# A change to a kernel

A Trainium2 kernel in raw Bass. Each change is traced through the code before it is run; then its result is given, and at the end why.

## The inputs

From the reference program:

~~~python
D_MODEL = 1024
BATCH = 1
SEQ = 1024
DEPTH = 1
N_MIXERS = 4
EPS = 1e-6
LN_EPS = 1e-5
CHUNK = 128
D_FF = 4 * D_MODEL
GM_WIDTH = 2 * D_MODEL
GM_GROUPS = 8
GM_GDIM = GM_WIDTH // GM_GROUPS
S5_WIDTH = D_MODEL
S5_GROUP = 16
S5_GROUPS = S5_WIDTH // S5_GROUP
S5_STATE = 64
S5_DT_MIN = 1e-3
S5_DT_MAX = 1e-1
RET_HEADS = max(4, D_MODEL // 256)
RET_DK = D_MODEL // RET_HEADS
RET_DV = 2 * RET_DK
RET_QD = RET_HEADS * RET_DK
RET_VD = RET_HEADS * RET_DV
ROPE_BASE = 10000.0
SC_WIDTH = D_MODEL
CONV_WIDTH = 3
kernel_name = "interleaved_hybrid_gmlp_s5_retnet_shortconv"
~~~

The reference program's inputs, by name, type and shape:

~~~text
x: float32 [1, 1024, 1024]
norm1_g: float32 [1, 1024]
norm2_g: float32 [1, 1024]
mlp_w1: float32 [1, 1024, 4096]
mlp_w2: float32 [1, 4096, 1024]
final_g: float32 [1024]
a_w_in: float32 [1, 1024, 4096]
a_ln_g: float32 [1, 2048]
a_ws: float32 [1, 8, 128, 128]
a_bs: float32 [1, 8, 128]
a_w_out: float32 [1, 2048, 1024]
b_w_in: float32 [0, 1024, 1024]
b_log_dt: float32 [0, 64]
b_a_re: float32 [0, 64, 64]
b_a_im: float32 [0, 64, 64]
b_b_re: float32 [0, 64, 64, 16]
b_b_im: float32 [0, 64, 64, 16]
b_c_re: float32 [0, 64, 16, 64]
b_c_im: float32 [0, 64, 16, 64]
b_d: float32 [0, 1024]
b_w_glu: float32 [0, 1024, 2048]
c_w_in: float32 [0, 1024, 6144]
c_gn_g: float32 [0, 2048]
c_w_out: float32 [0, 2048, 1024]
d_w_in: float32 [0, 1024, 3072]
d_conv_w: float32 [0, 3, 1, 1024]
d_w_out: float32 [0, 1024, 1024]
~~~

## The kernel

This version passes the check below. Parts that the changes do not touch are left out, as marked.

~~~python
from contextlib import ExitStack
import concourse.bass as bass
from concourse import mybir
F32 = mybir.dt.float32
F32R = mybir.dt.float32r
ALU = mybir.AluOpType
ACT = mybir.ActivationFunctionType
P = 128
T = 1024
D = 1024
W = 2 * D
F = 4 * D
GROUPS = 8
NB = 512
MT = T // P
KT = D // P
JT = W // P
BANKS = 8
QT = NB // P
# ... lines 20 to 24 left out
S_SINGLE = ["a11", "a12", "s2", "s1", "s3", "s4", "a22"]
S_DOUBLE = ["a11", "s1", "s2", "s4", "s3", "a12", "a22"]
COMBOS = ["a12", "s2", "s1", "s3", "s4", "a22"]
STEPPED = {0: ["a11", "a12", "s2", "s1"], 4: ["a11", "a12", "s2", "s1", "s3", "s4", "a22"]}
REGIONS = ["a11", "a12", "a22", "s2", "s3", "s4", "s1"]
# ... lines 30 to 67 left out
def trunk(nc, x, norm1_g, norm2_g, mlp_w1, mlp_w2, final_g, a_w_in, a_ln_g, a_ws, a_bs, a_w_out, out):
    x_v = x.rearrange("a (m p) d -> p (a m) d", p=P)
# ... lines 70 to 75 left out
    with ExitStack() as ctx:
        def at(name, shape, offset, dt=F32):
            return nc.alloc_sbuf_tensor_at(name, shape, dt, offset=offset)
        def sem(name):
            return ctx.enter_context(nc.semaphore(name))
        BASE = 4224
        REGION = 16384
        HALF = 8192
# ... lines 84 to 86 left out
        v0_at = ring_at + 2 * HALF
        small_at = v0_at + HALF
        def region(name):
            return BASE + REGION * REGIONS.index(name)
        high = {s: at(f"{s}_high", [P, QT, NB], region(s), F32R) for s in REGIONS}
        low = {s: at(f"{s}_low", [P, QT, NB], region(s) + HALF, F32R) for s in REGIONS}
        raw_a11 = at("raw_a11", [P, QT, NB], region("s3"))
        raw_a21 = at("raw_a21", [P, QT, NB], region("s3") + HALF)
        raw_s3 = at("raw_s3", [P, QT, NB], region("s3") + HALF)
        raw_a12 = at("raw_a12", [P, QT, NB], region("s4"))
        raw_s2 = at("raw_s2", [P, QT, NB], region("s4") + HALF)
        raw_s4 = at("raw_s4", [P, QT, NB], region("s4") + HALF)
        raw_s1 = at("raw_s1", [P, QT, NB], region("s1") + HALF)
        raw_a22 = at("raw_a22", [P, QT, NB], region("a22") + HALF)
        raw_of = {"a12": raw_a12, "s2": raw_s2, "s1": raw_s1, "s3": raw_s3, "s4": raw_s4, "a22": raw_a22}
        quad_a11 = at("quad_a11", [P, 4 * QT, P], region("a11"))
        quad_a21 = at("quad_a21", [P, 4 * QT, P], region("a22") + HALF)
        quad_a12 = at("quad_a12", [P, 4 * QT, P], region("s2"))
        quad_a22 = at("quad_a22", [P, 4 * QT, P], region("s1"))
        junk = at("junk", [P, 4, NB], region("s1"))
        junk_low = at("junk_low", [P, 4, NB], region("a22"))
        memory = at("left_and_right", [P, (r_at - BASE) // 2048, NB], BASE)
# ... lines 109 to 111 left out
        quarter = [view(q_at + HALF * i, QT) for i in range(4)]
        pair_b11 = view(region("s2"), 2 * QT)
        pair_b12 = view(region("s3"), 2 * QT)
        pair_b22 = view(region("s4"), 2 * QT)
        pair_t2 = view(region("s1"), 2 * QT)
        left3 = view(region("a22"), QT)
        rows = at("rows", [P, MT, D], r_at)
        block_of = {"c11": rows[:, 0:4, 0:NB], "c12": rows[:, 0:4, NB:], "c21": rows[:, 4:8, 0:NB],
                    "c22": rows[:, 4:8, NB:]}
        ring_high = [at(f"ring_high{e}", [P, NB], ring_at + 4096 * e, F32R) for e in range(4)]
        ring_low = [at(f"ring_low{e}", [P, NB], ring_at + 4096 * e + 2048, F32R) for e in range(4)]
        pair_at = [ring_at, ring_at + HALF, region("a12"), region("a12") + HALF, region("s4")]
        pair_high = [at(f"pair_high{e}", [P, 2, NB], pair_at[e], F32R) for e in range(5)]
# ... lines 125 to 131 stand in the diff
        scratch = at("scratch", [P, 3, NB], small_at + HALF)
        tiny_at = [small_at + HALF + 6144]
        def tiny(name, shape):
            size = 4
            for s in shape[1:]:
                size *= s
            t = at(name, shape, tiny_at[0])
            tiny_at[0] += (size + 31) // 32 * 32
            return t
        ident = tiny("ident", [P, P])
        gains = tiny("gains", [P, KT + JT])
        g2_fours = tiny("g2_fours", [P, 2, QT])
        neg_g2 = tiny("neg_g2", [P, 2, QT])
        g1, ln_g = gains[:, 0:KT], gains[:, KT:]
        table_load = tiny("table_load", [P, 1])
        eps = tiny("eps", [P, 1])
        neg_g1 = tiny("neg_g1", [P, KT])
# ... lines 149 to 158 left out
        def later(name, shape):
# ... lines 160 to 162 left out
            t = at(name, shape, sums_at[0])
# ... lines 164 to 176 left out
        ps = ctx.enter_context(nc.psum_tensor("banks", [P, BANKS, NB], F32))
# ... lines 178 to 190 left out
        def y_quadrant(blk, q):
            return y_dram[BLOCKS.index(blk)].rearrange("(t r) (q c) -> q r t c", r=32, q=4)[q]
        def weight(n, b):
            kb, fb = int(b[1]) - 1, int(b[2]) - 1
            if n < 4:
                c = (W + D * n if n < 2 else D * (n - 2)) + NB * fb
                return w_in_v[:, 4 * kb:4 * kb + 4, c:c + NB]
            kb = 1 - kb
            c = D * (n - 4) + NB * fb
            return w1_fours[:, kb, :, c:c + NB]
        def weight_double(d, h, b):
            kb, fb = int(b[1]) - 1, int(b[2]) - 1
            source, first = (w_out_v, 8 * h) if d == 0 else (w2_v, 16 * (d - 1) + 8 * h)
# ... lines 204 to 210 stand in the diff
        rows_landed = {b: sem(f"rows_landed_{b}") for b in BLOCKS}
# ... lines 212 to 217 stand in the diff
        g2_landed = sem("g2_landed")
        quads_landed = {b: sem(f"quads_landed_{b}") for b in ("a11", "a21", "a12", "a22")}
        pool_quads_landed = {b: sem(f"pool_quads_landed_{b}") for b in ("a21", "a12", "a22")}
        y_turned = sem("y_turned")
        y_scaled = sem("y_scaled")
        g2_negated = sem("g2_negated")
        v_stored = {b: sem(f"v_stored_{b}") for b in BLOCKS}
        y_stored = {b: sem(f"y_stored_{b}") for b in BLOCKS}
        sum_stored = {s: sem(f"sum_stored_{s}") for s in REGIONS}
        out_stored = sem("out_stored")
        last_stored = sem("last_stored")
        unit_begun = sem("unit_begun")
        full = [sem(f"full{b}") for b in range(BANKS)]
        drained = [sem(f"drained{b}") for b in range(BANKS)]
# ... lines 232 to 238 stand in the diff
        t_made = {t: sem(f"t_made_{t}") for t in ("t1", "t2", "t3", "t4")}
        relued = sem("relued")
        p5_added = sem("p5_added")
        acted = sem("acted")
        normed = sem("normed")
        gated = sem("gated")
        s_summed = sem("s_summed")
        ident_zero = sem("ident_zero")
        ident_done = sem("ident_done")
        ws_turned = sem("ws_turned")
        ws_masked = sem("ws_masked")
        gains_negated = sem("gains_negated")
# ... lines 251 to 285 left out
        def left_index(d, half):
            b = left_buffer(d, half)
            if b == 2:
                return (region("a22") - BASE) // 2048
# ... lines 290 to 312 left out
        def result(bank):
            return ps[:, bank, :].rearrange("p (i h) -> p h i", h=2)
        def filled(eng, what, bank):
            eng.wait_ge(full[bank], fill[what, bank] + 1)
        def emptied(eng, what, bank):
            eng.wait_ge(drained[bank], fill[what, bank] + 1)
# ... lines 319 to 321 left out
        def combo_count(n, s, k=3):
            before = ["a11"] + COMBOS
# ... lines 324 to 335 left out
        def _(pe):
            def begin_fill(what, bank):
                fill[what, bank] = fills[bank]
                if fills[bank]:
                    pe.wait_ge(drained[bank], fills[bank])
                fills[bank] += 1
            def products(bank, stat_high, stat_low, mov_high, mov_low, start, stop, begins):
                mov_high, mov_low = walked(mov_high), walked(mov_low)
                first = nc.tensor.matmul(ps[:, bank, :], stat_high, mov_high, start=start, stop=False,
# ... lines 345 to 347 left out
                nc.tensor.matmul(ps[:, bank, :], stat_high, mov_low, start=False, stop=False, skip_group_check=True)
                last = nc.tensor.matmul(ps[:, bank, :], stat_low, mov_high, start=False, stop=stop,
                                        skip_group_check=True)
                if stop:
                    last.then_inc(full[bank], 1)
            def single_unit(n, pos, k):
# ... lines 354 to 361 left out
                for m in range(4):
                    bank = set_of(slot(n, pos))[m]
                    if k == 0:
                        begin_fill(("product", n, pos), bank)
                    c = slice(m * P, (m + 1) * P)
                    starts = pos in CHAIN_START or (pos == 5 and kind(n) == "u")
                    start, stop = k == 0 and starts, k == 3
                    if kind(n) == "v":
                        products(bank, high[s][:, k, c], low[s][:, k, c], ring_high[e][:, :], ring_low[e][:, :],
                                 start, stop, m == 0)
                    else:
                        products(bank, ring_high[e][:, c], ring_low[e][:, c], high[s][:, k, :], low[s][:, k, :],
                                 start, stop, m == 0)
# ... lines 375 to 383 stand in the diff
                                          stop=False, skip_group_check=True)
                    if m == 0:
                        mm.then_inc(unit_begun, 1)
                first_turn(1)
                pe.wait_ge(combo_low, 1)
                for m in range(4):
                    c = slice(m * P, (m + 1) * P)
                    nc.tensor.matmul(ps[:, banks[m], :], rows_low[:, c], walked(ring_high[0][:, :]), start=False,
                                     stop=False, skip_group_check=True)
                pe.wait_ge(low_done, unit(0, 0, 0) + 1)
                for m in range(4):
                    c = slice(m * P, (m + 1) * P)
                    nc.tensor.matmul(ps[:, banks[m], :], rows_high[:, c], walked(ring_low[0][:, :]), start=False,
                                     stop=False, skip_group_check=True)
            def double_unit(d, pos, k):
# ... lines 399 to 401 left out
                for m in range(4):
                    bank = set_of(slot_double(d, pos))[m]
                    if k == 0:
                        begin_fill(("double", d, pos), bank)
# ... lines 406 to 418 left out
                        products(bank, pair_high[e][:, left, c], pair_low[e][:, left, c],
                                 pair_high[e][:, right, :], pair_low[e][:, right, :], False, k == 7, m == 0)
            def mini(n, blk):
                held = rows[:, 4:8, 0:NB] if blk == "c12" else spare
                banks = chain_set(n) if blk == "c21" else other_set(n)
                fb = int(blk[2]) - 1
                pe.wait_ge(normed, norm_count(n, blk, 3))
                for m in range(4):
                    begin_fill(("mini", n, blk), banks[m])
                    g = 4 * (n - 2) + 2 * fb + m // 2
                    for c in range(4):
                        mm = nc.tensor.matmul(ps[:, banks[m], c * P:(c + 1) * P], held[:, c, m * P:(m + 1) * P],
                                              ws_t[:, g, :], start=True, stop=True)
# ... lines 432 to 448 stand in the diff
                pe.wait_ge(x_landed[blk], 16)
                for k in range(4):
                    begin_fill(("turn", 0, blk), banks[k])
                    f = (4 * kb + k) * P
                    for c in range(4):
                        tr = nc.tensor.transpose(ps[:, banks[k], c * P:(c + 1) * P],
                                                 rows[:, 4 * tb + c, f:f + P], ident[:, :])
                    tr.then_inc(full[banks[k]], 1)
            def single(n):
                for pos in range(7):
                    for k in range(4):
                        if n == 0 and pos == 0 and k == 0:
                            first_unit()
                        else:
                            single_unit(n, pos, k)
                        if n == 0 and pos == 0 and k == 0:
                            first_turn(2)
                            first_turn(3)
                        if n == 0 and pos == 0 and k > 0:
                            turn({1: "a12", 2: "a21", 3: "a22"}[k], set_of(1))
                        if pos == 4 and k == 1 and kind(n) == "u":
                            if n == 2:
                                pe.wait_ge(ws_masked, 1)
                            mini(n, "c11")
                        if pos == 0 and k == 2 and n == 3:
                            mini(2, "c21")
                        if pos == 6 and k == 1 and kind(n) == "u":
                            mini(n, "c22")
                if kind(n) == "u":
                    mini(n, "c12")
            def double(d):
                for pos in range(7):
                    for k in range(4 if (d, pos) == (2, 6) else 8):
# ... lines 482 to 493 stand in the diff
            for n in range(4, 8):
                single(n)
            double(1)
            double(2)
            last_units()
        @block.sync
        def _(sp):
            counts = {}
            def load(key, dst, src, signal, name):
                counts[name] = counts.get(name, 0) + 16
                landed[key] = (signal, counts[name])
                sp.dma_start(dst, src).then_inc(signal, 16)
            def load_weight(n, b):
# ... lines 507 to 528 left out
            def left_freed(d, half):
# ... lines 530 to 535 left out
                elif half == 2:
                    n = 3 if d == 0 else 7
                    filled(sp, ("product", n, 6), set_of(slot(n, 6))[3])
# ... lines 539 to 551 left out
            def store_block(n, blk):
# ... lines 553 to 555 left out
                else:
                    store_sum(n, {"c11": "a11", "c22": "a22", "c12": "a12"}[blk], block_of[blk])
# ... lines 558 to 575 left out
            def single(n):
# ... lines 577 to 604 left out
                if n in (3, 7):
                    filled(sp, ("product", n, 2), set_of(slot(n, 2))[3])
# ... lines 607 to 618 left out
                if kind(n) == "u":
                    for bank in other_set(n):
                        filled(sp, ("mini", n, "c11"), bank)
# ... lines 622 to 631 left out
                else:
# ... lines 633 to 635 left out
                    filled(sp, ("product", n, 4), set_of(slot(n, 4))[3])
# ... lines 637 to 644 left out
                else:
                    filled(sp, ("product", n, 5), set_of(slot(n, 5))[3])
# ... lines 647 to 649 left out
                if kind(n) == "u":
                    for bank in other_set(n):
                        filled(sp, ("mini", n, "c22"), bank)
                    load_v(n, "c21")
            def load_rows(d, blk):
                load(("rows", d, blk), block_of[blk],
                     {"c11": x_v[:, 0:4, 0:NB], "c12": x_v[:, 0:4, NB:], "c21": x_v[:, 4:8, 0:NB],
                      "c22": x_v[:, 4:8, NB:]}[blk] if d == 0 else y_of(blk), rows_landed[blk], f"rows_{blk}")
# ... lines 658 to 661 left out
            def double(d):
# ... lines 663 to 665 left out
                if d < 2:
# ... lines 667 to 673 left out
                    sp.wait_ge(sum_stored["a11"], last)
# ... lines 675 to 681 left out
                    if d == 0:
                        for bank in chain_set(3):
                            filled(sp, ("mini", 3, "c21"), bank)
# ... lines 685 to 739 left out
                if d == 0:
                    load_quads("a11", "c12", quad_a11)
# ... lines 742 to 747 left out
                if d == 0:
                    y_final(sp, "c22")
                    move_quads(sp, "a21", "c22", quad_a21, (0, 1))
# ... lines 751 to 754 left out
                if d == 0:
# ... lines 756 to 760 left out
                    sp.wait_ge(pool_quads_landed["a12"], 128)
                    sp.dma_start(y_of("c11"), block_of["c11"]).then_inc(y_stored["c11"], 16)
                    sp.wait_ge(low_done, unit_double(0, 6, 3) + 1)
                    load_sum("t2", "b12")
                    sp.wait_ge(low_done, unit_double(0, 6, 7) + 1)
                    load_weight(4, "b22")
                    y_final(sp, "c21")
                    sp.wait_ge(low_done, unit_double(0, 6, 7) + 1)
                    move_quads(sp, "a22", "c21", quad_a22, (0, 1))
                    sp.wait_ge(quads_landed["a22"], 128)
                    sp.wait_ge(pool_quads_landed["a22"], 128)
                    sp.wait_ge(low_done, unit(4, 0, 3) + 1)
                    load_sum("t3", "b11")
# ... lines 774 to 781 stand in the diff
            load_x("a12", 0, NB, NB)
            load(("b11", 0), quarter[0][:, 2:4, :], weight(0, "b11")[:, 2:4, :], quarter_landed[0], "quarter0")
            load_x("a21", 4, 0, NB)
            load_weight(0, "b21")
            load_x("a22", 4, NB, NB)
            load_weight(0, "b12")
            sp.wait_ge(*landed["b21", 0])
            load_weight(0, "b22")
            for q in range(4):
                sp.dma_start(ws_quads[32 * q:32 * q + 32, :, :], ws_v[:, :, 32 * q:32 * q + 32]).then_inc(ws_landed, 16)
            sp.dma_start(bias[:, :, :].rearrange("p g t -> p (g t)"),
                         a_bs.rearrange("a g t -> a (g t)").to_broadcast([P, GROUPS * P])).then_inc(bias_landed, 16)
            sp.dma_start(g2_fours[:, :, :], norm2_g.rearrange("a (h p j) -> p (a h) j", h=2, j=4)).then_inc(g2_landed, 16)
            for n in range(4):
                single(n)
            double(0)
            for n in range(4, 8):
                single(n)
            double(1)
            double(2)
            for m in range(7):
                sp.wait_ge(o_done, m + 1)
                sp.wait_ge(o_done_b, m + 1)
                sp.dma_start(out_v[:, m], rows[:, m]).then_inc(out_stored, 16)
            sp.wait_ge(o_done, MT)
            sp.dma_start(out_v[:, 7, 0:NB], rows[:, 7, 0:NB]).then_inc(out_stored, 16)
            sp.wait_ge(last_stored, 16)
# ... lines 809 to 816 stand in the diff
                elif pos in (0, 1, 5):
                    act.wait_ge(*landed[["b11", "b21", "", "", "", "b22"][pos], n])
                else:
                    act.wait_ge(t_summed, t_sum(n, {2: 1, 3: 0, 4: 2, 6: 3}[pos]))
            def right_place(n, pos):
                return quarter[places(n)[(RIGHT_PLACE_SUMS if n == 4 else RIGHT_PLACE)[pos]]]
            def split_high(n, pos, k):
                if pos == 7:
                    n, pos = n + 1, 0
                u = unit(n, pos, k)
                if u == 0:
                    act.wait_ge(first_landed, 16)
                elif u == 1:
# ... lines 830 to 834 left out
                elif n == 4 and pos == 0:
                    filled(act, ("double", 0, 6), set_of(slot_double(0, 6))[3])
                elif u >= 4 and k < 3:
                    act.wait_ge(unit_begun, done(u - 4))
                elif u >= 4:
                    before = (n, pos - 1) if pos else (n - 1, 6)
                    filled(act, ("product", *before), set_of(slot(*before))[3])
                nc.scalar.activation(ring_high[k][:, :], right_place(n, pos)[:, k, :], ACT.Copy)\
                  .then_inc(high_done, 1)
            def split_pair_high(d, pos, k):
# ... lines 845 to 857 left out
                if d < 2 and j < 2:
                    filled(act, ("product", last, 1), set_of(slot(last, 1))[3])
                elif d < 2 and j == 2:
                    act.wait_ge(unit_begun, done(u - 5))
                elif d < 2 and j == 3:
                    filled(act, ("product", last, 6), set_of(slot(last, 6))[3])
# ... lines 864 to 867 left out
                else:
                    before = (d, pos - 1) if pos else (d - 1, 6)
                    filled(act, ("double", *before), set_of(slot_double(*before))[3])
# ... lines 871 to 877 left out
            def evict_turned(blk, banks, steps=range(4)):
                dst = {"a11": raw_a11, "a12": raw_a12, "a21": raw_a21, "a22": raw_a22}[blk]
                kb = int(blk[2]) - 1
                for k in steps:
                    f = 4 * kb + k
                    filled(act, ("turn", 0, blk), banks[k])
                    if blk == "a11":
                        act.wait_ge(combo_low, k + 1)
                    nc.scalar.activation(dst[:, k, :], ps[:, banks[k], :], ACT.Copy, scale=g1[:, f:f + 1])\
                      .then_inc(drained[banks[k]], 1)
            def first_high(k):
                filled(act, ("turn", 0, "a11"), 4 + k)
                nc.scalar.activation(high["a11"][:, k, :], ps[:, 4 + k, :], ACT.Copy, scale=g1[:, k:k + 1])\
# ... lines 891 to 897 left out
            def high_a11():
                for k in range(4):
                    act.wait_ge(y_scaled, k + 1)
                    nc.scalar.activation(high["a11"][:, k, :], raw_a11[:, k, :], ACT.Copy).then_inc(combo_high, 1)
            def high_turned(s, steps=range(4)):
                if s == "a12":
                    act.wait_ge(unit_begun, done(unit_double(0, 6, 5)))
                for k in steps:
                    act.wait_ge(y_turned, {"a12": 8, "a22": 12}[s] + k + 1)
                    nc.scalar.activation(high[s][:, k, :], raw_of[s][:, k, :], ACT.Copy,
                                         scale=g2_fours[:, 0, k:k + 1]).then_inc(combo_high, 1)
            def high_step(n, s, k):
                act.wait_ge(combo_sum, combo_sum_count(n, s, k))
                nc.scalar.activation(high[s][:, k, :], raw_of[s][:, k, :], ACT.Copy).then_inc(combo_high, 1)
            def high_combo(n, s):
                if s == "a22":
                    for bank in set_of(1):
                        emptied(act, ("turn", 0, "a22"), bank)
                else:
                    act.wait_ge(combo_sum, combo_sum_count(n, "s1" if (n, s) == (0, "s3") else s))
                nc.scalar.activation(high[s][:, :, :], raw_of[s][:, :, :], ACT.Copy).then_inc(combo_high, 1)
            def snap(n, i, rows_of=range(4)):
# ... lines 920 to 926 left out
                elif n > 2:
                    act.wait_ge(s_summed, s_sum(n - 1, 0))
                    act.wait_ge(sum_stored[["a11", "s4", "s2"][i]], stored(["a11", "s4", "s2"][i], n - 1))
                for m in rows_of:
                    filled(act, ("product", n, pos), banks[m])
                    nc.scalar.activation(halves(block_of[blk][:, m, :]), result(banks[m]), ACT.Copy,
                                         scale=-1.0 if n >= 4 and blk == "c12" else 1.0)\
                      .then_inc(drained[banks[m]], 1)
            def finished(n, blk, m):
                pos = {"c11": 1, "c22": 4, "c12": 5, "c21": 6}[blk]
                bank = set_of(slot(n, pos))[m]
                if blk == "c21":
                    filled(act, ("product", n, pos), bank)
# ... lines 940 to 942 left out
            def activate(n, blk):
# ... lines 944 to 952 left out
                if kind(n) == "v":
                    act.wait_ge(x_inverted, 1)
                    for m in range(4):
                        src = finished(n, blk, m)
                        t = 4 * (int(blk[1]) - 1) + m
                        nc.scalar.activation(halves(block_of[blk][:, m, :]), src, ACT.Gelu_apprx_tanh, scale=x_rstd[:, t:t + 1])\
                          .then_inc(drained[banks[m]] if blk == "c21" else acted, 1)
# ... lines 960 to 969 left out
                for m in range(4):
                    src = finished(n, blk, m)
                    nc.scalar.activation(halves(block_of[blk][:, m, :]), src, ACT.Relu)\
                      .then_inc(drained[banks[m]] if blk == "c21" else relued, 1)
# ... lines 974 to 997 left out
            def high_a12(k):
                emptied(act, ("turn", 0, "a12"), set_of(1)[k])
                nc.scalar.activation(high["a12"][:, k, :], raw_a12[:, k, :], ACT.Copy).then_inc(combo_high, 1)
            def single(n):
                if n == 0:
# ... lines 1003 to 1013 left out
                    evict_turned("a22", set_of(1))
# ... lines 1015 to 1124 left out
                if n == 0:
                    high_combo(0, "a22")
                if n == 4:
                    high_turned("a22")
# ... lines 1129 to 1142 left out
            def double(d):
                for pos in range(7):
# ... lines 1145 to 1148 left out
                    if pos == 5 and d == 2:
                        nc.scalar.activation(table_load[:, :], ident[:, 0:1], ACT.Sqrt)
# ... lines 1151 to 1184 left out
            nc.scalar.activation(table_load[:, :], ident[:, 0:1], ACT.Sqrt)
            def square_x(steps, first, end):
                for m in steps:
                    if (m, first) in ((0, NB), (4, 0)):
                        act.wait_ge(x_landed["a12" if m == 0 else "a21"], 16)
                    if m == 4:
                        act.wait_ge(x_landed["a22"], 16)
# ... lines 1192 to 1200 left out
                    nc.scalar.activation((junk if m < 4 else junk_low)[:, blocks, :], rows[:, m, first:end].rearrange("p (b f) -> p b f", f=NB),
# ... lines 1202 to 1204 left out
            emptied(act, "g1", 7)
# ... lines 1206 to 1209 left out
            evict_turned("a11", set_of(1), (0, 1))
# ... lines 1211 to 1219 left out
            def finish_b(m):
                act.wait_ge(o_multiplied, m + 1)
                act.wait_ge(o_step, 3 if m < 4 else m)
                nc.scalar.activation(rows[:, m, NB:], rows[:, m, NB:], ACT.Copy, scale=o_rstd[:, m:m + 1])\
# ... lines 1224 to 1233 left out
            act.dma_start(out_v[:, 7, NB:], rows[:, 7, NB:]).then_inc(last_stored, 16)
        @block.vector
        def _(dve):
            def raw_rows(k):
                nc.vector.tensor_scalar(raw_a11[:, k, :], ps[:, 4 + k, :], g1[:, k:k + 1], None, ALU.mult)\
                  .then_inc(drained[4 + k], 1)
            def s3_rows(k):
                filled(dve, ("turn", 0, "a21"), 4 + k)
                emptied(dve, ("turn", 0, "a11"), 4 + k)
                dve.wait_ge(gains_negated, 1)
                nc.vector.scalar_tensor_tensor(out=raw_s3[:, k, :], in0=ps[:, 4 + k, :], scalar=neg_g1[:, k:k + 1],
                                               in1=raw_a11[:, k, :], op0=ALU.mult, op1=ALU.add)\
                  .then_inc(drained[4 + k], 1)
            def scale_u(n, blk):
# ... lines 1248 to 1251 left out
                nc.vector.tensor_tensor(block_of[blk], block_of[blk],
                                        scale_b[:, half:half + 1, :].to_broadcast([P, QT, NB]), ALU.mult)\
                  .then_inc(u_scaled, 1)
            def scale_c21(n):
                for bank in other_set(n):
                    filled(dve, ("mini", n, "c12"), bank)
                for m in range(4):
                    bank = chain_set(n)[m]
                    filled(dve, ("product", n, 6), bank)
                    nc.vector.tensor_tensor(halves(block_of["c21"][:, m, :]), result(bank), halves(scale_b[:, 1, :]),
                                            ALU.mult)\
                      .then_inc(drained[bank], 1)
# ... lines 1264 to 1302 left out
            def sum_t_double(d, i, h):
# ... lines 1304 to 1307 left out
                    dve.wait_ge(low_done, unit_double(d, 0, 4 * h + 3) + 1)
                    args = pair_b11[:, c], pair_b12[:, c], pair_b11[:, c]
                elif i == 1:
                    dve.wait_ge(*landed["b22", d, h])
                    dve.wait_ge(t_summed, t_sum_double(d, h))
                    args = pair_t2[:, c], pair_b22[:, c], pair_b11[:, c]
                elif i == 2:
                    dve.wait_ge(t_summed, t_sum_double(d, h))
                    args = pair_b12[:, c], pair_b22[:, c], pair_b12[:, c]
                else:
                    dve.wait_ge(*landed["b21", d, h])
                    dve.wait_ge(low_done, unit_double(d, 2, 4 * h + 3) + 1)
                    args = pair_t2[:, c], pair_b11[:, c], pair_t2[:, c]
# ... lines 1321 to 1327 stand in the diff
                                               in1=high["a11"][:, k, :].bitcast(F32), op0=ALU.mult, op1=ALU.subtract)\
                  .then_inc(combo_low, 1)
            def low_a11(n, k):
                dve.wait_ge(combo_high, high_count(n, "a11", k))
                nc.vector.tensor_tensor(low["a11"][:, k, :], raw_a11[:, k, :], high["a11"][:, k, :].bitcast(F32),
                                        ALU.subtract).then_inc(combo_low, 1)
            def low_turned(s, steps=range(4)):
                for k in steps:
                    dve.wait_ge(combo_high, high_count(4, s, k))
                    nc.vector.scalar_tensor_tensor(out=low[s][:, k, :], in0=raw_of[s][:, k, :],
                                                   scalar=g2_fours[:, 0, k:k + 1],
                                                   in1=high[s][:, k, :].bitcast(F32), op0=ALU.mult, op1=ALU.subtract)\
                      .then_inc(combo_low, 1)
            def low_step(n, s, k):
                dve.wait_ge(combo_high, high_count(n, s, k))
                nc.vector.tensor_tensor(low[s][:, k, :], raw_of[s][:, k, :], high[s][:, k, :].bitcast(F32),
                                        ALU.subtract).then_inc(combo_low, 1)
            def low_combo(n, s):
                dve.wait_ge(combo_high, high_count(n, s))
                nc.vector.tensor_tensor(low[s][:, :, :], raw_of[s][:, :, :], high[s][:, :, :].bitcast(F32),
                                        ALU.subtract).then_inc(combo_low, 1)
            def turn_y(blk, steps=range(4)):
                src, dst = {"a11": (quad_a11, raw_a11), "a21": (quad_a21, raw_a21), "a12": (quad_a12, raw_a12),
                            "a22": (quad_a22, raw_a22)}[blk]
                dve.wait_ge(quads_landed[blk], 64 if blk == "a11" else 128)
                if blk != "a11":
# ... lines 1354 to 1357 left out
            def s2_step(k):
                emptied(dve, ("turn", 0, "a22"), set_of(1)[k])
                emptied(dve, ("turn", 0, "a21"), set_of(1)[k])
# ... lines 1361 to 1370 left out
            def sum_turned(s, steps=range(4)):
                for k in steps:
# ... lines 1373 to 1384 left out
                    nc.vector.scalar_tensor_tensor(out=out[:, k, :], in0=left[:, k, :], scalar=gain[:, k:k + 1],
                                                   in1=right[:, k, :], op0=ALU.mult, op1=op).then_inc(combo_sum, 1)
            def add_block(n, blk, steps=range(4)):
# ... lines 1388 to 1391 left out
                for m in steps:
                    bank = set_of(slot(n, pos))[m]
                    emptied(dve, ("product", n, kept), set_of(slot(n, kept))[m])
                    filled(dve, ("product", n, pos), bank)
                    piece = halves(block_of[blk][:, m, :])
                    if n >= 4 and blk == "c22":
                        nc.vector.tensor_tensor(piece, piece, result(bank), ALU.subtract).then_inc(drained[bank], 1)
                    else:
                        nc.vector.tensor_tensor(piece, result(bank), piece, ALU.add).then_inc(drained[bank], 1)
            ADD_TO = ["c11", "c22", "c12", "c12", "c22", "c11", "c21"]
            def add_rows(d, pos, steps=range(4)):
# ... lines 1403 to 1405 left out
                if before is None and d < 2:
                    dve.wait_ge(*landed["rows", d, blk])
                elif before is None:
                    before = d - 1, Y_FINAL[blk]
                for m in steps:
                    bank = set_of(slot_double(d, pos))[m]
                    filled(dve, ("double", d, pos), bank)
# ... lines 1413 to 1415 left out
                    if d == 0:
                        nc.vector.tensor_tensor(piece, result(bank), piece, ALU.add).then_inc(drained[bank], 1)
                    else:
                        nc.vector.scalar_tensor_tensor(
                            out=piece, in0=result(bank), scalar=y_r2[:, 4 * tb + m:4 * tb + m + 1], in1=piece,
                            op0=ALU.mult, op1=ALU.add).then_inc(drained[bank], 1)
# ... lines 1422 to 1430 left out
            def gate_sum(n, blk, m):
# ... lines 1432 to 1435 left out
                filled(dve, ("mini", n, blk), banks[m])
# ... lines 1437 to 1439 left out
                nc.vector.scalar_tensor_tensor(
                    out=scratch[:, j % 3, :].rearrange("p (c t) -> p c t", t=P),
                    in0=ps[:, banks[m], :].rearrange("p (c t) -> p c t", t=P), scalar=ln_g[:, f:f + 1],
                    in1=bias[:, g:g + 1, :].to_broadcast([P, QT, P]), op0=ALU.mult, op1=ALU.add)\
                  .then_inc(drained[banks[m]], 1)
            def gate_product(n, blk, m):
# ... lines 1446 to 1452 left out
                nc.vector.tensor_tensor(block_of[blk][:, m, :], scratch[:, j % 3, :], block_of[blk][:, m, :],
                                        ALU.mult).then_inc(gated, 1)
# ... lines 1455 to 1465 left out
            def sum_s(n, i):
# ... lines 1467 to 1486 left out
                elif i == 2:
                    dve.wait_ge(sum_stored["a22"], 16 * (last + 1))
# ... lines 1489 to 1544 left out
            def turned_products():
# ... lines 1546 to 1552 left out
                turn_y("a22", [0])
# ... lines 1554 to 1557 left out
                turn_y("a22", [1])
# ... lines 1559 to 1561 left out
                turn_y("a22", [2])
# ... lines 1563 to 1566 left out
                turn_y("a22", [3])
# ... lines 1568 to 1584 left out
            def single(n):
# ... lines 1586 to 1613 left out
                if n == 2:
# ... lines 1615 to 1623 left out
                    nc.vector.scalar_tensor_tensor(out=ln_shift[:, :], in0=ln_mv[:, :, 0], scalar=-1.0,
                                                   in1=ln_rstd[:, :], op0=ALU.mult, op1=ALU.mult).then_inc(ln_step, 1)
# ... lines 1626 to 1635 left out
                if n == 1:
                    dve.wait_ge(g2_landed, 16)
                    nc.vector.tensor_scalar(neg_g2[:, :, :], g2_fours[:, :, :], -1.0, None, ALU.mult)\
# ... lines 1639 to 1700 left out
                else:
# ... lines 1702 to 1707 left out
                    if n == 0:
                        low_combo(0, "a22")
                    if n == 4:
                        low_turned("a22")
# ... lines 1712 to 1726 left out
            def double(d):
# ... lines 1728 to 1765 left out
                for pos in range(1, 7):
                    if d == 1 and pos == 1:
                        dve.wait_ge(y_squared, 16)
                        nc.vector.tensor_scalar(y_ms_a[:, :], y_sq[:, 1, :], 1.0 / D, EPS, ALU.mult, ALU.add)\
                          .then_inc(y_step, 1)
                        dve.wait_ge(y_step, 1)
                        nc.vector.scalar_tensor_tensor(out=y_ms[:, :], in0=y_sq[:, 0, :], scalar=1.0 / D,
                                                       in1=y_ms_a[:, :], op0=ALU.mult, op1=ALU.add).then_inc(y_step, 1)
# ... lines 1774 to 1780 left out
                    if d == 0 and pos == 6:
                        turn_y("a21", [2])
                        low_a11(4, 2)
                        low_a11(4, 3)
                    for k in range(4, 8):
# ... lines 1786 to 1791 left out
                        if d == 0 and pos == 5 and k < 7:
                            turn_y("a11", [k - 3])
                        if d == 0 and pos == 5 and k == 7:
                            turn_y("a21", [0])
                        if d == 0 and pos == 6 and k == 4:
                            turn_y("a21", [3])
# ... lines 1798 to 1801 left out
                        if d == 2 and pos == 6 and k == 5:
                            dve.wait_ge(o_squared, 8)
                            nc.vector.tensor_scalar(o_ms_a[:, :], o_sq[:, 1, :], 1.0 / D, EPS, ALU.mult, ALU.add)\
# ... lines 1805 to 1809 left out
                    for k in range(4):
# ... lines 1811 to 1817 left out
                        if pos < 6 or d == 1:
# ... lines 1819 to 1823 left out
                            if (d, pos, k) == (0, 4, 2):
                                turn_y("a11", [0])
# ... lines 1826 to 1828 left out
                            if (d, pos, k) == (0, 5, 1):
                                turn_y("a21", [1])
                        elif d == 0:
                            split_low(3, 7, k)
            def finish_first():
                dve.wait_ge(o_squared, 12)
                dve.wait_ge(o_step, 1)
                nc.vector.scalar_tensor_tensor(out=o_ms[:, :], in0=o_sq[:, 0, 0:4], scalar=1.0 / D,
                                               in1=o_ms_a[:, 0:4], op0=ALU.mult, op1=ALU.add).then_inc(o_step, 1)
                dve.wait_ge(o_rooted, 1)
                nc.vector.reciprocal(o_rstd[:, 0:4], o_rms[:, 0:4]).then_inc(o_step, 1)
                dve.wait_ge(o_step, 3)
                finish_a(0)
# ... lines 1842 to 1856 stand in the diff
            first_low(3)
            raw_rows(2)
            raw_rows(3)
            split_low(0, 0, 2)
            split_low(0, 0, 3)
            for n in range(4):
                single(n)
            double(0)
            for n in range(4, 8):
                single(n)
            double(1)
            double(2)
            finish_a(1)
# ... lines 1870 to 1882 left out
        def _(pool):
            nc.gpsimd.memset(ident[:, :], 0.0).then_inc(ident_zero, 1)
            pool.wait_ge(ident_zero, 1)
            nc.gpsimd.affine_select(out=ident[:, :], in_=ident[:, :], compare_op=ALU.not_equal, fill=1.0,
# ... lines 1887 to 1908 left out
            move_quads(nc.gpsimd, "a21", "c22", quad_a21, (2, 3), pool_quads_landed)
# ... lines 1910 to 1914 left out
            move_quads(nc.gpsimd, "a22", "c21", quad_a22, (2, 3), pool_quads_landed)
            pool.wait_ge(final_landed, 16)
            for m in range(MT):
                pool.wait_ge(o_squared, m + 1)
                nc.gpsimd.tensor_tensor(rows[:, m, NB:], rows[:, m, NB:], final_b[:, NB:], ALU.mult)\
                  .then_inc(o_multiplied, 1)
_INS = ["x", "norm1_g", "norm2_g", "mlp_w1", "mlp_w2", "final_g", "a_w_in", "a_ln_g", "a_ws", "a_bs", "a_w_out"]
# ... lines 1922 to 1936 left out
~~~

## The check

Each version is built for the chip and then run in the instruction-level simulator with its race detector on. The run must end, and the outputs must be finite and agree with the reference within bounds. A version can fail by a data race, a semaphore race, a deadlock, NaN or inf, wrong values, a read of memory that it has not written, or a refusal by the build. The simulator fills memory that was never written with NaN and refuses most reads of bytes that still belong to an earlier tile.

## Change 1, to the kernel above

~~~diff
--- before.py
+++ after.py
@@ -125,7 +125,8 @@
         pair_low = [at(f"pair_low{e}", [P, 2, NB], pair_at[e] + 4096, F32R) for e in range(5)]
         spare = at("spare", [P, QT, NB], v0_at)
         ws_quads = at("ws_quads", [P, 4 * GROUPS, 32], v0_at)
-        gain_rows = at("gain_rows", [KT + JT, P], v0_at + 4096)
+        g1_rows = at("g1_rows", [KT, P], v0_at + 4096)
+        gain_rows = at("gain_rows", [JT, P], v0_at + 4096 + 4 * P)
         ws_t = at("ws_t", [P, GROUPS, P], small_at)
         final_b = at("final_b", [P, D], small_at)
         bias = at("bias", [P, GROUPS, P], small_at + 4096)
@@ -204,7 +205,7 @@
             return source[:, first + 4 * kb:first + 4 * kb + 4, NB * fb:NB * (fb + 1)]
         def summed_of(d, h):
             return (2, 4, 6)[d] + h
-        x_landed = {b: sem(f"x_landed_{b}") for b in ("a11_first", "a11_second", "a11_right", "a12", "a21", "a22")}
+        x_landed = {b: sem(f"x_landed_{b}") for b in ("a11_top", "a11_first", "a11_second", "a11_right", "a12", "a21", "a22")}
         quarter_landed = [sem(f"quarter_landed{i}") for i in range(4)]
         pair_landed = {(b, h): sem(f"pair_landed_{b}_{h}") for b in ("b11", "b12", "b22") for h in range(2)}
         left3_landed = sem("left3_landed")
@@ -212,6 +213,7 @@
         spare_landed = sem("spare_landed")
         v12_landed = sem("v12_landed")
         g1_landed = sem("g1_landed")
+        gains_landed = sem("gains_landed")
         ws_landed = sem("ws_landed")
         bias_landed = sem("bias_landed")
         final_landed = sem("final_landed")
@@ -232,7 +234,9 @@
         high_done = sem("high_done")
         low_done = sem("low_done")
         combo_high = sem("combo_high")
+        first_turned = sem("first_turned")
         first_rounded = sem("first_rounded")
+        filler_set = sem("filler_set")
         combo_low = sem("combo_low")
         combo_sum = sem("combo_sum")
         t_summed = sem("t_summed")
@@ -375,9 +379,9 @@
             def first_unit():
                 banks = set_of(slot(0, 0))
                 rows_high, rows_low = high["a11"][:, 0, :], low["a11"][:, 0, :]
-                pe.wait_ge(first_rounded, 1)
                 pe.wait_ge(high_done, unit(0, 0, 0) + 1)
                 for m in range(4):
+                    pe.wait_ge(first_rounded, 1 + m // 2)
                     begin_fill(("product", 0, 0), banks[m])
                     c = slice(m * P, (m + 1) * P)
                     mm = nc.tensor.matmul(ps[:, banks[m], :], rows_high[:, c], walked(ring_high[0][:, :]), start=True,
@@ -432,17 +436,26 @@
                     mm.then_inc(full[banks[m]], 1)
             def warm(count):
                 for _ in range(count):
-                    nc.tensor.matmul(ps[:, 0, 0:P], ident[:, :], ident[:, :], start=True, stop=True)
+                    nc.tensor.matmul(ps[:, 0, 0:P], scratch[:, 0, 0:P], scratch[:, 0, 0:P], start=True, stop=True)
             def turn_g1():
-                pe.wait_ge(g1_landed, 32)
+                pe.wait_ge(g1_landed, 16)
                 begin_fill("g1", 7)
-                nc.tensor.transpose(ps[:, 7, 0:KT + JT], gain_rows[:, :], ident[0:KT + JT, 0:KT + JT]).then_inc(full[7], 1)
+                nc.tensor.transpose(ps[:, 7, 0:KT], g1_rows[:, :], ident[0:KT, 0:KT]).then_inc(full[7], 1)
+            def turn_gains():
+                pe.wait_ge(gains_landed, 16)
+                begin_fill("gains", 6)
+                nc.tensor.transpose(ps[:, 6, 0:JT], gain_rows[:, :], ident[0:JT, 0:JT]).then_inc(full[6], 1)
             def first_turn(k):
-                pe.wait_ge(x_landed[["a11_first", "a11_second", "a11_right", "a11_right"][k]], 16)
+                pe.wait_ge(x_landed[["a11_top", "a11_second", "a11_right", "a11_right"][k]], 16)
                 begin_fill(("turn", 0, "a11"), 4 + k)
                 for c in range(4):
+                    if (k, c) == (0, 2):
+                        warm(1)
+                        pe.wait_ge(x_landed["a11_first"], 16)
                     tr = nc.tensor.transpose(ps[:, 4 + k, c * P:(c + 1) * P], rows[:, c, k * P:(k + 1) * P],
                                              ident[:, :])
+                    if (k, c) == (0, 1):
+                        tr.then_inc(first_turned, 1)
                 tr.then_inc(full[4 + k], 1)
             def turn(blk, banks):
                 tb, kb = int(blk[1]) - 1, int(blk[2]) - 1
@@ -482,12 +495,13 @@
                         double_unit(d, pos, k)
                         if d == 0 and pos == 0 and k == 3:
                             mini(3, "c21")
+            pe.wait_ge(filler_set, 1)
+            warm(3)
             pe.wait_ge(ident_done, 1)
-            warm(2)
             turn_g1()
             warm(1)
             first_turn(0)
-            warm(3)
+            turn_gains()
             for n in range(4):
                 single(n)
             double(0)
@@ -774,8 +788,9 @@
                     sp.dma_start(y_of("c21"), block_of["c21"]).then_inc(y_stored["c21"], 16)
             def load_x(blk, t, f, width):
                 sp.dma_start(rows[:, t:t + 4, f:f + width], x_v[:, t:t + 4, f:f + width]).then_inc(x_landed[blk], 16)
-            load_x("a11_first", 0, 0, P)
+            sp.dma_start(rows[:, 0:2, 0:P], x_v[:, 0:2, 0:P]).then_inc(x_landed["a11_top"], 16)
             sp.dma_start(quarter[0][:, 0:1, :], weight(0, "b11")[:, 0:1, :]).then_inc(first_landed, 16)
+            sp.dma_start(rows[:, 2:4, 0:P], x_v[:, 2:4, 0:P]).then_inc(x_landed["a11_first"], 16)
             load_x("a11_second", 0, P, P)
             sp.dma_start(quarter[0][:, 1:2, :], weight(0, "b11")[:, 1:2, :]).then_inc(second_landed, 16)
             load_x("a11_right", 0, 2 * P, 2 * P)
@@ -809,8 +824,8 @@
             sp.wait_ge(out_stored, 16 * MT)
         @block.scalar
         def _(act):
-            act.dma_start(gain_rows[0:KT, :], norm1_g.rearrange("a (k p) -> (a k) p", p=P)).then_inc(g1_landed, 16)
-            act.dma_start(gain_rows[KT:KT + JT, :], a_ln_g.rearrange("a (k p) -> (a k) p", p=P)).then_inc(g1_landed, 16)
+            act.dma_start(g1_rows[:, :], norm1_g.rearrange("a (k p) -> (a k) p", p=P)).then_inc(g1_landed, 16)
+            act.dma_start(gain_rows[:, :], a_ln_g.rearrange("a (k p) -> (a k) p", p=P)).then_inc(gains_landed, 16)
             def right_ready(n, pos):
                 if n == 4 and pos in SUM_OF:
                     act.wait_ge(*landed[SUM_OF[pos], 4])
@@ -1321,7 +1336,7 @@
                 nc.vector.tensor_tensor(*args, ALU.subtract).then_inc(t_summed, 1)
             def first_low(k):
                 if k == 0:
-                    dve.wait_ge(first_rounded, 1)
+                    dve.wait_ge(first_rounded, 2)
                 else:
                     dve.wait_ge(combo_high, k)
                 nc.vector.scalar_tensor_tensor(out=low["a11"][:, k, :], in0=ps[:, 4 + k, :], scalar=g1[:, k:k + 1],
@@ -1842,15 +1857,21 @@
             def finish_a(m):
                 nc.vector.scalar_tensor_tensor(out=rows[:, m, 0:NB], in0=rows[:, m, 0:NB], scalar=o_rstd[:, m:m + 1],
                                                in1=final_b[:, 0:NB], op0=ALU.mult, op1=ALU.mult).then_inc(o_done, 1)
+            nc.vector.memset(scratch[:, 0, 0:P], 0.0).then_inc(filler_set, 1)
             filled(dve, "g1", 7)
             nc.vector.tensor_scalar(neg_g1[:, :], ps[:, 7, 0:KT], -1.0, None, ALU.mult).then_inc(gains_negated, 1)
-            nc.vector.tensor_copy(gains[:, :], ps[:, 7, 0:KT + JT]).then_inc(drained[7], 1)
+            nc.vector.tensor_copy(gains[:, 0:KT], ps[:, 7, 0:KT]).then_inc(drained[7], 1)
             emptied(dve, "g1", 7)
+            dve.wait_ge(first_turned, 1)
+            nc.vector.tensor_scalar(high["a11"][:, 0, 0:2 * P], ps[:, 4, 0:2 * P], g1[:, 0:1], None, ALU.mult)\
+              .then_inc(first_rounded, 1)
             filled(dve, ("turn", 0, "a11"), 4)
-            nc.vector.tensor_scalar(high["a11"][:, 0, :], ps[:, 4, :], g1[:, 0:1], None, ALU.mult)\
+            nc.vector.tensor_scalar(high["a11"][:, 0, 2 * P:], ps[:, 4, 2 * P:], g1[:, 0:1], None, ALU.mult)\
               .then_inc(first_rounded, 1)
             first_low(0)
             split_low(0, 0, 0)
+            filled(dve, "gains", 6)
+            nc.vector.tensor_copy(gains[:, KT:], ps[:, 6, 0:JT]).then_inc(drained[6], 1)
             first_low(1)
             split_low(0, 0, 1)
             first_low(2)
~~~

### Trace

1. The diff, hunk by hunk.
 - Buffers: `gain_rows` [24,128] splits into `g1_rows` [8,128] at v0_at+4096 and `gain_rows` [16,128] at v0_at+4608.
 - New semaphores: `x_landed["a11_top"]`, `gains_landed`, `first_turned`, `filler_set`.
 - `first_unit`: the wait on `first_rounded` moves into the loop with the value `1 + m // 2`.
 - `warm` multiplies `scratch[:, 0, 0:P]` into bank 0 instead of `ident`.
 - `turn_g1` transposes 8 rows into bank 7; the new `turn_gains` transposes 16 rows into bank 6.
 - `first_turn(0)` gains a `warm(1)` and a wait before c=2, and an increment at c=1, in bank 4.
 - PE prologue: a wait on `filler_set`, `warm(3)`, then `turn_gains()` after `first_turn(0)`.
 - SP: the first x load becomes two. ACT: the two gain loads go to separate semaphores.
 - `first_low(0)` waits for 2.
 - DVE: a memset of scratch, a split copy of gains, and the rounding of bank 4 in two halves.

2. Buffers. `ws_quads` takes 4·8·32·4 = 4096 bytes from v0_at. `g1_rows` takes the next 512 and `gain_rows` the 512 after that, ending at v0_at+5120, inside the 8192 bytes of `spare`. The two do not overlap. The printed lines do not show the first load of `spare`, so its wait cannot be checked here. Each of the two is filled by one ACT DMA with its own semaphore, and PE waits for 16 on that semaphore before the transpose. This closes.

3. Are the new transposes legal? `ps[:, 7, 0:KT]` is 128 by 8, the input is [8,128] and the identity `ident[0:8, 0:8]`. For gains the sizes are 16. The outputs lie within one bank each, fp32. `turn_g1` comes after `pe.wait_ge(ident_done, 1)`, and so does everything later that reads `ident`. Closed.

4. Does `warm` read unwritten bytes? DVE's first instruction is `nc.vector.memset(scratch[:, 0, 0:P], 0.0).then_inc(filler_set, 1)`, and PE waits for `filler_set` 1 before `warm(3)`. The later `warm` calls follow on the same engine. Bank 0 receives zeros with `start=True`; the later product starts with `start=True` too and overwrites them. Scratch sits at small_at+8192, after `bias`, which ends there. Its later writer on DVE, `gate_sum`, follows `filled` on a mini product, long after on PE. Closed.

5. Bank 6 counts. `begin_fill("gains", 6)` finds fills[6]=0 and records 0; `full[6]` becomes 1. DVE waits for 1, copies, and `drained[6]` becomes 1. `first_turn(2)` then finds fills[6]=1, waits for `drained[6]` 1 and records 1; readers through `filled` wait for `full[6]` 2. `raw_rows(2)` brings `drained[6]` to 2. The numbers come from `fill`, so they shift together.
 Could it deadlock? PE in `first_unit` needs `combo_low` 1 and `low_done` 1, both from DVE instructions ahead of the gains copy. The copy needs `full[6]` 1, from `turn_gains`, which PE issues before `first_unit`. No cycle.

6. The gains halves. g1 is written by `tensor_copy(gains[:, 0:KT], ...)`, with `emptied(dve, "g1", 7)` before DVE's first use; ACT has `emptied(act, "g1", 7)`. The ln half is written in the copy that raises `drained[6]`. Is `gate_sum`, its reader on DVE, ordered after it? PE's refill of bank 6 waits for that increment, and DVE's later waits hang on PE's later fills. Ordered through PE.

7. x loads. Columns 0..127 of rows tiles 0 and 1 land on `a11_top`, tiles 2 and 3 on `a11_first`, each raised once by 16. `first_turn(0)` waits for `a11_top` before c=0 and for `a11_first` before c=2, so c=0,1 read only tiles 0,1 and c=2,3 only tiles 2,3. No shared semaphore between the two DMAs. Waits of `square_x` for the first tiles fall in lines left out; the printed ones show nothing amiss.

8. `first_rounded`. Two DVE instructions raise it to 1 and 2. PE: m=0 and m=1 wait for 1 and read columns 0:128 and 128:256, written by the first half. m=2 and m=3 wait for 2 and read 256:512. `first_low(0)` reads all 512 columns after 2. Values match.

9. The early read of bank 4. PE issues transposes c=0 and c=1 into columns 0:256 of bank 4, the second with `tr.then_inc(first_turned, 1)`. Then come `warm(1)` into bank 0, `pe.wait_ge(x_landed["a11_first"], 16)`, and c=2, c=3 into columns 256:512 of the same bank 4.
 DVE does `dve.wait_ge(first_turned, 1)` and then reads `ps[:, 4, 0:2 * P]`, all 128 partitions.
 What holds c=2 back until that read ends? PE waits only for a DMA between c=1 and c=2. `first_rounded`, which the read raises, is next waited for by PE in `first_unit`, after c=3. `begin_fill` ran once, before c=0.
 What holds the DVE read back until c=3? Only the second half has `filled(dve, ("turn", 0, "a11"), 4)`. So the read and the writes of c=2 and c=3 have no order in either direction.

10. Do disjoint columns save it? The Trainium skill's PSUM page says that a TensorE write and a VectorE read on one bank and 32-partition quadrant at once collide even at disjoint columns, that the hardware does not arbitrate, and that readers mostly get wrong data. Both sides here use all four quadrants of bank 4. The bytes themselves are disjoint, so a byte-only check would find nothing, but the bank rule is broken.
 Could the timing keep them apart? The `warm(1)` is one 128-column matmul, and `a11_first` is issued two DMAs after `a11_top`. That DMA may already have landed when PE reaches its wait, since DMA completion is not ordered against DVE. Spacing is a delay, not an order.

11. The rest of the prologue. The second half reads bank 4 after `full[4]`, with c=3 done. `turn_gains` writes bank 6 while DVE reads bank 4, which are different banks. ACT's `first_high(1)` reads bank 5 after its own fill. No second conflict appears.

12. Weighing. Counts, buffers, identity slices and waits all close. What remains is step 9: PE writes bank 4 while DVE may read it, unordered on every schedule by the semaphores, even if not overlapping in time on each. Being disjoint in bytes, it would yield right values if untouched by a bank check, which leaves some chance of a pass. The forecast is a reported PSUM bank conflict between the transposes c=2, c=3 and the first rounding.

Verdict before the run: it fails with a data race (chance of passing: 24 in 100).

### Result

The version failed with a data race.

~~~text
PsumBankConflict: PSUM bank conflict (core 0): DVE READ(banks) and the earlier PE WRITE(banks) both use PSUM bank 4, partitions 0-31, and nothing orders them: the earlier instruction is PE instruction #10 and engine DVE is only synchronized with PE instructions through #7.
Prior Instruction I-149 :  PE Matmult out=[dt.float32@banks_set+2432:[[4096, 128], [1, 128]]] in=[dt.float32@ident_105_set:[[128, 128], [1, 128]], dt.float32@rows_78_set+3072:[[8192, 128], [1, 128]]] start_tensor_calc=True stop_tensor_calc=True is_transpose=True tile_size=(128, 128) tile_position=(0, 0)  update:S[full4]++1
Current Instruction I-8656 : DVE TensorScalarPtr wait:S[first_turned]>=1 out=[dt.float32r@a11_high_49_set:[[2048, 128], [1, 256]]] in=[dt.float32@banks_set+2048:[[4096, 128], [1, 256]], dt.float32@gains_106_set:[[24, 128], [1, 1]]] op0=AluOpType.mult reverse0=False op1=AluOpType.bypass reverse1=False apply_transpose=False is_tensor_scalar_addr=False is_scalar_tensor_tensor=False is_tensor_tensor_scan=False negate_second_output=False  update:S[first_rounded]++1
~~~

## Trying a fix

Step 9 found this fault. PE instruction #10 is transpose c=3, at offset 2432 in bank 4; I-8656 is the early rounding, which reads 256 columns from 2048. `first_turned` covers PE only through #7, c=1. PE must wait for `first_rounded` 1 before c=2.

~~~diff
--- before.py
+++ after.py
@@ -452,4 +452,5 @@
                     if (k, c) == (0, 2):
                         warm(1)
+                        pe.wait_ge(first_rounded, 1)
                         pe.wait_ge(x_landed["a11_first"], 16)
                     tr = nc.tensor.transpose(ps[:, 4 + k, c * P:(c + 1) * P], rows[:, c, k * P:(k + 1) * P],
~~~

Transposes c=2 and c=3 now follow the first rounding, which needs only `first_turned` and the drained g1 copy, both supplied by earlier PE work, so no cycle forms. The second increment of `first_rounded` comes after `full[4]` and after the counted one. Bank 6 and its shifted counts already close. What remains is left-out code: the first load of `spare` or reads of the split x tiles could hide another fault. Chance of passing: 88 in 100.

The patched version passed the check.

The pass confirms that the added wait on `first_rounded` closes the reported conflict and that no second fault shows in the check; it was not run on a chip. The patch cures the fault. It gives up the overlap of the first rounding with c=2 and c=3, and keeps both x loads and both roundings split. The "must" in the sentence before the patch is too strong: one rounding after `full[4]` would also give an order. The forecast's remaining risk was a guess at left-out lines.

## Why change 1 failed

The deciding rule, on the Trainium skill's PSUM page, goes by bank and 32-partition quadrant, not by bytes. Before the change, one `filled(dve, ("turn", 0, "a11"), 4)` stood ahead of the only rounding of bank 4, so that read followed all four transposes.

A chip would be harmed whenever the accesses overlap: the skill page gives `PSUM_COLLISION` and mostly wrong reads, even at disjoint columns. Whether they overlap in time there is not run.

The trace in hindsight. The forecast of the failure was right, and by the real cause. Steps 9 and 10 decided it and hold, and the patched version bears them out: one wait between c=1 and c=2 was enough. The result settles step 12's doubt whether byte-disjoint accesses would escape: the checker goes by bank. It names c=3 as the earlier write; c=2 was unordered in the same way, but the message does not name it. Step 7's remark on the first tiles of `square_x`, step 2's on the load of `spare` and step 11's on the call of `first_high(1)` rest on left-out lines. The patched version passed with those lines unchanged, and no second fault was named.

To carry over. When a change lets VectorE or ScalarE read part of a PSUM bank before TensorE has finished filling it, check that a semaphore orders the read against every remaining write to that bank and quadrant; disjoint columns do not suffice.
